# A change to a kernel

A Trainium2 kernel in raw Bass. Each change is traced through the code before it is run; then its result is given, and at the end why.

## The inputs

From the reference program:

~~~python
D_MODEL = 1024
BATCH = 1
SEQ = 1024
DEPTH = 2
DEC_BATCH = 8
DEC_SEQ = 16
PAST_LEN = 1024
CHUNK = 64
Q_BLOCK = 128
N_EVEN = (DEPTH + 1) // 2
N_ODD = DEPTH // 2
DN_ALPHA = (2.0 * DEPTH) ** 0.25
DN_BETA = (8.0 * DEPTH) ** -0.25
LN_EPS = 1e-5
NORM_EPS = 1e-6
ROPE_THETA = 500000.0
MLA_HEADS = 8
MLA_Q_LORA = 256
MLA_KV_LORA = 256
MLA_NOPE = 64
MLA_ROPE = 32
MLA_V = 64
MLA_SCALE = (MLA_NOPE + MLA_ROPE) ** -0.5
RET_HEADS = 8
RET_DK = 64
RET_DV = 64
RET_THETA = 10000.0
GLA_HEADS = 4
GLA_DK = 64
GLA_DV = 128
GLA_LOW_RANK = 16
GLA_GATE_NORM = 16.0
SWA_HEADS = 8
SWA_KV_HEADS = 2
SWA_GROUP = SWA_HEADS // SWA_KV_HEADS
SWA_HD = 64
WINDOW = 128
WINDOW_CHUNKS = WINDOW // CHUNK
SWA_ROT = SWA_HD // 4
SWA_SCALE = SWA_HD ** -0.5
D_FF = 2816
CONV_W = 3
EVEN_SIZES = (MLA_Q_LORA, MLA_KV_LORA, MLA_ROPE, RET_HEADS * RET_DK, RET_HEADS * RET_DK, RET_HEADS * RET_DV, RET_HEADS * RET_DV)
IN_EVEN = sum(EVEN_SIZES)
IN_ODD = sum(ODD_SIZES)
~~~

The reference program's inputs, by name, type and shape:

~~~text
x_prompt: float32 [1, 1024, 1024]
x_sample: float32 [8, 16, 1024]
cache_mla_ckv: float32 [1, 8, 1024, 256]
cache_mla_kpe: float32 [1, 8, 1024, 32]
state_ret: float32 [1, 8, 8, 64, 64]
state_gla: float32 [1, 8, 4, 64, 128]
cache_swa_k: float32 [1, 8, 128, 2, 64]
cache_swa_v: float32 [1, 8, 128, 2, 64]
state_ffn_conv: float32 [2, 8, 2, 5632]
w_in_even: float32 [1, 1024, 2592]
mla_q_norm: float32 [1, 256]
mla_w_uq: float32 [1, 256, 768]
mla_kv_norm: float32 [1, 256]
mla_w_ukv: float32 [1, 256, 1024]
ret_norm: float32 [1, 512]
w_out_even: float32 [1, 1024, 1024]
w_in_odd: float32 [1, 1024, 2320]
gla_w_a2: float32 [1, 16, 256]
gla_b_a: float32 [1, 256]
gla_norm: float32 [1, 512]
swa_sinks: float32 [1, 8]
w_out_odd: float32 [1, 1024, 1024]
ffn_w_up: float32 [2, 1024, 5632]
ffn_conv_w: float32 [2, 3, 5632]
ffn_conv_b: float32 [2, 5632]
ffn_w_down: float32 [2, 2816, 1024]
ln_mix_g: float32 [2, 1024]
ln_mix_b: float32 [2, 1024]
ln_ffn_g: float32 [2, 1024]
ln_ffn_b: float32 [2, 1024]
~~~

## The kernel

This version passes the check below. Parts that the changes do not touch are left out, as marked.

~~~python
from contextlib import contextmanager
import numpy as np
import concourse.bass as bass
from concourse import mybir
F = mybir.dt.float32
R = mybir.dt.float32r
ACT = mybir.ActivationFunctionType
ALU = mybir.AluOpType
AX = mybir.AxisListType
P = 128
D = 1024
KD = D // P
SEQ = 1024
TP = SEQ // P
NT = TP + 1
# ... lines 16 to 26 left out
FF = 2816
NJ = FF // P
# ... lines 29 to 31 left out
class Chain:
    def __init__(self, eng, sem):
        self.eng, self.sem, self.done, self.n, self.i, self.per = eng, sem, 0, 0, None, 0
    def __call__(self, ins):
        self.n += 1
        ins.then_inc(self.sem, 1)
        self.eng.wait_ge(self.sem, self.done + self.n + (0 if self.i is None else self.i * self.per))
    @contextmanager
    def loop(self, count, per):
        self.done, self.n, self.per = self.done + self.n, 0, per
        with self.eng.Fori(0, count) as i:
            self.i = i
            yield i
        assert self.n == per, (str(self.sem), "links in a turn:", self.n)
        self.done, self.n, self.i = self.done + count * per, 0, None
class Ctx:
    def __init__(self, nc, A):
        self.nc, self.A = nc, A
    def sb(self, name, shape, dt=F):
        return self.nc.alloc_sbuf_tensor(name, shape, dt)
    def sem(self, name):
        return self.nc.alloc_semaphore(name=name)
def one(ap, i):
    return ap[bass.ds(i, 1)].squeeze(0)
class Split:
    def __init__(self, c, name, n, width, src, ring=4, raw=None):
# ... lines 58 to 62 left out
        self.w_hi = c.sem(name + "_hi_done")
        self.w_split = [c.sem(f"{name}_split_{e}") for e in ("pool", "dve")]
    def load(self, sp, i=0, ks=None):
# ... lines 66 to 68 left out
    def make_hi(self, act, i=0, ks=None):
        for k in ks or range(self.n):
            act.wait_ge(self.ld[k % self.ring], i * (self.n // self.ring) * 16 + (k // self.ring + 1) * 16)
            self.c.nc.scalar.activation(self.hi[:, k, :], self.raw[:, k % self.ring, :], ACT.Copy).then_inc(self.w_hi, 1)
# ... lines 73 to 75 left out
    def make_lo(self, eng, ops, half, i=0, ks=None):
        for k in ks or range(half, self.n, 2):
            eng.wait_ge(self.w_hi, i * self.n + k + 1)
            ops.tensor_tensor(self.lo[:, k, :], self.raw[:, k % self.ring, :],
                              self.hi[:, k, :].bitcast(F), ALU.subtract).then_inc(self.w_split[half], 1)
# ... lines 81 to 91 left out
        last = mm3(c.nc, out, (c.xTh[:, k, xs], c.xTl[:, k, xs]), (w.hi[:, k, cols], w.lo[:, k, cols]),
                   k == 0, k == KD - 1)
    return last
def phase_latents(c, M):
    nc, A, PS = c.nc, c.A, c.PS
# ... lines 97 to 100 left out
    xl, xh = c.sem("x_chunk_loaded"), c.sem("x_chunk_hi")
    xl = [xl] + [c.sem(f"x_chunk_loaded{k}") for k in range(1, KD)]
    xs_ = c.sem("x_chunk_split")
    ms = c.sem("masks_loaded")
# ... lines 105 to 109 left out
    prj, ev, tr, tev, kp = (c.sem("lat_" + s) for s in ("projected", "evacuated", "transposed", "latT_ready", "kpe_projected"))
    rs_in, rs_out, nd, ld, outs, dch, ach = (c.sem("lat_" + s) for s in
                                       ("squares", "rstd", "normed", "consts", "stored", "dve", "act"))
    with nc.Block() as block:
        @block.sync
        def _(sp):
            for k in range(KD):
                sp.dma_start(raw[:, k, :], A["xT"][:, k * TOK:(k + 1) * TOK]).then_inc(xl[k], 16)
                w.load(sp, ks=(k,))
            sp.dma_start(c.ident[:], A["ident"]).then_inc(ms, 16)
            sp.dma_start(c.masks[:], A["masks"]).then_inc(ms, 16)
            sp.dma_start(nrm[:], A["lat_norm"].partition_broadcast(P)).then_inc(ld, 16)
            sp.dma_start(M.T[64:128, :], A["kpe_tab"]).then_inc(ld, 16)
            sp.wait_ge(nd, 1)
            sp.dma_start(A["o_ckv_p"].rearrange("(t p) c -> p t c", p=P), lat[:, 0:TP, 256:512]).then_inc(outs, 16)
            sp.dma_start(A["o_ckv_s"], lat[:, TP, 256:512]).then_inc(outs, 16)
            sp.wait_ge(kp, 4)
            sp.dma_start(A["o_kpe"], M.KT[64:96, :]).then_inc(outs, 16)
            sp.wait_ge(outs, 48)
            sp.wait_ge(ms, 32)
        @block.gpsimd
        def _(pool):
            w.free_slots(pool)
            w.make_lo(pool, nc.gpsimd, 0)
        @block.tensor
        def _(pe):
            for k in range(KD):
                pe.wait_ge(xs_, k + 1)
                w.wait(pe, k)
                for t in range(WAVE):
                    ts = slice(t * P, (t + 1) * P)
# ... lines 141 to 143 left out
            for t in range(WAVE, NT):
                if t >= 8:
                    pe.wait_ge(ev, t - 7)
                project_tile(c, pe, w, t, PS[:, t % 8, :], slice(0, 512)).then_inc(prj, 1)
# ... lines 148 to 163 left out
        def _(act):
            for k in range(KD):
                act.wait_ge(xl[k], 16)
                nc.scalar.activation(c.xTh[:, k, :], raw[:, k, :], ACT.Copy).then_inc(xh, 1)
                w.make_hi(act, ks=(k,))
            for t in range(NT):
                act.wait_ge(prj, t + 1)
                for s in range(2):
                    if t or s:
                        act.wait_ge(ach, 2 * t + s)
                    nc.scalar.activation(sq[:], PS[:, t % 8, s * 256:(s + 1) * 256], ACT.Square,
                                         accum_out=ss[:, 2 * t + s:2 * t + s + 1]).then_inc(ach, 1)
                nc.scalar.activation(lat[:, t, :], PS[:, t % 8, :], ACT.Copy).then_inc(ev, 1)
            act.wait_ge(rs_in, 1)
            nc.scalar.activation(ss[:], ss[:], ACT.Ln).then_inc(ach, 1)
            act.wait_ge(ach, 2 * NT + 1)
            nc.scalar.activation(ss[:], ss[:], ACT.Exp, scale=-0.5).then_inc(rs_out, 1)
            for t in range(NT):
                act.wait_ge(tr, t + 1)
                nc.scalar.activation(M.latT[:, :, t * P:(t + 1) * P],
                                     PS[:, 6 + t % 2, :].rearrange("p (q n) -> p q n", q=4), ACT.Copy).then_inc(tev, 1)
        @block.vector
        def _(dve):
            link = Chain(dve, dch)
            for k in range(KD):
                dve.wait_ge(xh, k + 1)
                nc.vector.tensor_tensor(c.xTl[:, k, :], raw[:, k, :], c.xTh[:, k, :].bitcast(F), ALU.subtract).then_inc(xs_, 1)
# ... lines 191 to 194 left out
            nc.vector.tensor_scalar(ss[:], ss[:], 1.0 / 256, NORM_EPS, ALU.mult, ALU.add).then_inc(rs_in, 1)
# ... lines 196 to 210 left out
    link(nc.vector.tensor_reduce(out=mx, in_=scores, axis=AX.X, op=ALU.max))
    return nc.vector.tensor_scalar(nm, mx, -scale, None, ALU.mult)
def phase_mla_prompt(c, M):
    nc, A, PS = c.nc, c.A, c.PS
# ... lines 215 to 227 left out
    (wvl, wla, wlb, vp, vr, prj, ca, cd, kcp, ap_, ar, sc, nms, ex, tr, ptd, pta, pv, ow, dch) = (c.sem("mla_" + s) for s in names)
# ... lines 229 to 238 left out
    with nc.Block() as block:
        @block.gpsimd
        def _(pool):
            pool.sem_inc(ap_, 2)
            pool.sem_inc(ow, 1)
        @block.sync
        def _(sp):
            sp.dma_start(M.wuv[:], A["w_uv"]).then_inc(wvl, 16)
            sp.dma_start(M.rows[:], A["mla_rows"]).then_inc(wvl, 16)
            with sp.Fori(0, MLA_H // 2) as r:
                for x in range(2):
                    h = 2 * r + x
                    sp.wait_ge(ap_, h + 1)
                    sp.dma_start(wq[:, x], one(A["w_uq"], h)).then_inc(wl[x], 16)
                    sp.dma_start(wk[:, x], one(A["w_uk"], h)).then_inc(wl[x], 16)
                    sp.dma_start(wkT[:, x], one(A["w_ukT"], h)).then_inc(wl[x], 16)
# ... lines 255 to 338 left out
        def _(act):
            for t in range(TP):
                act.wait_ge(vp, t + 1)
                nc.scalar.activation(V[:, t, :], PS[:, t % 2, :], ACT.Copy).then_inc(vr, 1)
            with act.Fori(0, MLA_H // 2) as r:
# ... lines 344 to 351 left out
                def absorbed(x):
                    act.wait_ge(ap_, 2 * r + x + 3)
                    nc.scalar.activation(M.qabs[:, :, bass.ds(2 * r + x, 1), :].squeeze(2),
                                         PS[:, 7 if x else 5, 0:256].rearrange("p (s n) -> p s n", s=2), ACT.Copy).then_inc(ar, 1)
# ... lines 356 to 365 left out
                for u in range(U):
# ... lines 367 to 373 left out
                    if i >= 4:
                        act.wait_ge(tr, U * r + u + 1)
                        nc.scalar.activation(PTs[:, u % 2, 4:i + 1, :], PS[:, 5, 0:(i - 3) * P].rearrange("p (b n) -> p b n", n=P),
                                             ACT.Copy).then_inc(pta, 1)
# ... lines 378 to 418 left out
def phase_mla_sample(c, M):
    nc, A, PS = c.nc, c.A, c.PS
# ... lines 421 to 433 left out
    (kl0, kl1, ol_, vl, qd, sc, nms, ex, tr, pt, pv, orr, otr, otd, uv, dch) = (c.sem("ms_" + s) for s in names)
    rcd = c.sem("ms_reciprocal")
    kl = (kl0, kl1)
    scored = PS[:, 0:3, :].rearrange("p b n -> p (b n)")[:, 0:NK * P]
    def ge(eng, sem, v):
        if not isinstance(v, int) or v > 0:
            eng.wait_ge(sem, v)
# ... lines 441 to 450 left out
    with nc.Block() as block:
        @block.gpsimd
        def _(pool):
            for started in (otr, otd):
                pool.sem_inc(started, 1)
            pool.dma_start(ckv[:], A["c_ckv"][0]).then_inc(vl, 16)
            with pool.Fori(0, NB - 1) as b:
                pool.wait_ge(pv, b + 1)
                pool.dma_start(ckv[:], one(A["c_ckv"], b + 1)).then_inc(vl, 16)
        @block.sync
        def _(sp):
            sp.dma_start(M.KT[96:97, 0:NB * P], A["mla_own"]).then_inc(ol_, 16)
            def load(b, s):
                sp.dma_start(ckvT[:, s], one(A["c_ckvT"], b)).then_inc(kl[s], 16)
                sp.dma_start(kpeT[s][64:96, 0:PAST], one(A["c_kpeT"], b)).then_inc(kl[s], 16)
            load(0, 0)
            load(1, 1)
            with sp.Fori(0, NB // 2 - 1) as r:
                for s in range(2):
                    sp.wait_ge(sc, 2 * r + s + 1)
                    load(2 * r + 2 + s, s)
# ... lines 472 to 512 left out
        def _(act):
            def step(b, s, now, last1, last2):
                if now:
                    act.wait_ge(nms, b + 1)
                    nc.scalar.activation(Pb[:, s, :], scored, ACT.Exp, bias=nm[:, s:s + 1], scale=MLA_SCALE, accum_out=rs[:, s:s + 1]).then_inc(ex, 1)
                if last1:
                    act.wait_ge(tr, b)
                    nc.scalar.activation(PTs[:, 1 - s, 4:NK, :], PS[:, 4:6, :].rearrange("p b n -> p (b n)")[:, 0:(NK - 4) * P]
                                         .rearrange("p (b n) -> p b n", n=P), ACT.Copy).then_inc(pt, 1)
                if last2:
                    act.wait_ge(otr, b)
                    for q in range(2):
                        last = nc.scalar.activation(olT[:, q, :, bass.ds((b - 2) * ST, ST)],
                                                    PS[:, 7, q * P:(q + 1) * P].rearrange("p (h t) -> p h t", h=MLA_H), ACT.Copy)
                    last.then_inc(otd, 1)
            slots(act, step)
        @block.vector
        def _(dve):
# ... lines 531 to 536 left out
            def step(b, s, now, last1, last2):
                if now:
                    dve.wait_ge(sc, b + 1)
                    nc.vector.tensor_reduce(out=mx[:, s:s + 1], in_=scored, axis=AX.X, op=ALU.max).then_inc(dch, 1)
                    dve.wait_ge(dch, b + 1)
# ... lines 542 to 559 left out
def phase_linear(c, ret, G=None):
    nc, A, PS = c.nc, c.A, c.PS
# ... lines 562 to 594 left out
    (cl, prj, qkr, vgr, tr, qkT, sc, ptr, kv, sr, pv, orr, sti, sto, td, vmr, s0l, outs, s1r, dch, ach, qz, s0f, scr) = (c.sem(f"{tag}_{s}") for s in names)
    sgr = c.sem(tag + "_gate_scaled")
# ... lines 597 to 601 left out
    with nc.Block() as block:
        @block.sync
        def _(sp):
            sp.dma_start(nrm[:], A[tag + "_norm"].partition_broadcast(P)).then_inc(cl, 16)
            if ret:
                sp.dma_start(rC[:], A["ret_cos"]).then_inc(cl, 16)
                sp.dma_start(rS[:], A["ret_sin"]).then_inc(cl, 16)
                sp.dma_start(rp[:], A["ret_pow"]).then_inc(cl, 16)
                sp.dma_start(rG[:], A["ret_decay"]).then_inc(cl, 16)
            w.load(sp)
            def turn(i, more):
# ... lines 613 to 622 left out
                if ret:
                    for h in range(2):
                        sp.dma_start(one(A["o_ret_p"], 2 * i + h), S[64 * h:64 * h + 64, TP % 3, 64 * h:64 * h + 64]).then_inc(outs, 16)
                else:
                    sp.dma_start(one(A["o_gla_p"], i), S[:, TP % 3, :]).then_inc(outs, 16)
                sp.wait_ge(s1r, i + 2)
                if ret:
                    for h in range(2):
                        sp.dma_start(A["o_ret_s"][:, bass.ds(2 * i + h, 1)].squeeze(1).rearrange("b k v -> k b v"),
                                     SN[64 * h:64 * h + 64, :, 64 * h:64 * h + 64]).then_inc(outs, 16)
                else:
                    sp.dma_start(A["o_gla_s"][:, bass.ds(i, 1)].squeeze(1).rearrange("b k v -> k b v"), SN[:]).then_inc(outs, 16)
# ... lines 635 to 637 left out
            sp.wait_ge(outs, 16 * N_OUT * TURNS + 1)
        @block.gpsimd
        def _(pool):
# ... lines 641 to 647 left out
            pool.wait_ge(cl, 80 if ret else 16)
            def turn(i, more):
                pool.wait_ge(vgr, 9 * i + 9)
                for b in range(NB):
                    dst = vm[:, b, :].rearrange("p (h d) -> p h d", h=2) if ret else vm[:, b, :]
# ... lines 653 to 664 left out
        def _(pe):
            with pe.Fori(0, TURNS) as i:
# ... lines 667 to 708 left out
                for s in range(NT + 3):
                    if s < NT:
# ... lines 711 to 715 left out
                        project_tile(c, pe, w, s, PS[:, bank(s), 0:W], slice(0, W), i).then_inc(prj, 1)
# ... lines 717 to 725 left out
        def _(act):
            act.wait_ge(qz, 1)
            w.make_hi(act)
            def turn(i, more):
                act.wait_ge(td, i + 1)
                for s in range(NT + 3):
                    if s < NT:
# ... lines 733 to 735 left out
                        nc.scalar.activation(values(s), src.rearrange("p (h d) -> p h d", h=2) if ret else src, ACT.Copy).then_inc(vgr, 1)
                    if 0 <= s - 1 < NT:
# ... lines 738 to 742 left out
                        if ret:
                            nc.scalar.activation(QK[:, t % 3], PS[:, 2, 0:2 * P].rearrange("p (q n) -> p q n", q=2), ACT.Copy).then_inc(qkT, 1)
                        else:
                            nc.scalar.activation(QK[:, t % 3, 0, :], PS[0:64, 2, 0:P], ACT.Copy)
                            nc.scalar.activation(QK[:, t % 3, 1, :], PS[64:128, 2, 0:P], ACT.Copy).then_inc(qkT, 1)
                    if 0 <= s - 3 < NT:
                        t = s - 3
                        act.wait_ge(pv, 9 * i + t + 1)
                        nc.scalar.activation(os_[:, t, :], PS[:, 5, 0:P], ACT.Copy).then_inc(orr, 1)
# ... lines 752 to 759 left out
        def _(dve):
            link = Chain(dve, dch)
            w.make_lo(dve, nc.vector, 1)
            dve.wait_ge(cl, 80 if ret else 16)
            def turn(i, more):
# ... lines 765 to 785 left out
                def mask_and_state(t):
# ... lines 787 to 801 left out
                    else:
                        dve.wait_ge(kv, 9 * i + 9)
                        dve.wait_ge(s0l, 16 * HH * (i + 1))
                        dve.wait_ge(outs, 16 * N_OUT * i + 1)
# ... lines 806 to 815 left out
                dve.wait_ge(outs, 16 * N_OUT * i + 1)
# ... lines 817 to 848 left out
def phase_gates(c, G):
    nc, A, PS = c.nc, c.A, c.PS
# ... lines 851 to 856 left out
    (cl, prj, gr, on, lg, gt, su, srd, dn, dch, ach, _) = (c.sem("gate_" + s) for s in names)
    with nc.Block() as block:
        @block.sync
        def _(sp):
            sp.dma_start(wa[:], A["w_a2b"]).then_inc(cl, 16)
            w.load(sp)
            sp.wait_ge(cl, 16)
        @block.gpsimd
        def _(pool):
            w.free_slots(pool)
            w.make_lo(pool, nc.gpsimd, 0)
            nc.gpsimd.memset(gaT[:], 1.0).then_inc(on, 1)
        @block.tensor
        def _(pe):
# ... lines 871 to 876 left out
            pe.wait_ge(cl, 16)
# ... lines 878 to 896 left out
        def _(act):
            w.make_hi(act)
            act.wait_ge(on, 1)
            for q in range(3):
                act.wait_ge(prj, q + 1)
                nc.scalar.activation(gaT[0:16, q * GRP:(q + 1) * GRP], PS[0:16, q, 0:GRP], ACT.Copy).then_inc(gr, 1)
            act.wait_ge(lg, 1)
            af = a[:].rearrange("p t n -> p (t n)")
            nc.scalar.activation(af, lgp, ACT.Abs).then_inc(ach, 1)
            act.wait_ge(ach, 1)
            nc.scalar.activation(af, af, ACT.Exp, scale=-1.0).then_inc(ach, 1)
            act.wait_ge(ach, 2)
            nc.scalar.activation(af, af, ACT.Ln, bias=1.0).then_inc(ach, 1)
            act.wait_ge(su, 1)
            eB = G.eB[:].rearrange("p t n -> p (t n)")
            eN = G.eN[:].rearrange("p t n -> p (t n)")
            act.wait_ge(dn, 1)
            nc.scalar.activation(eB, a[:].rearrange("p t n -> p (t n)"), ACT.Exp)
            nc.scalar.activation(eN, a[:].rearrange("p t n -> p (t n)"), ACT.Exp, scale=-1.0)
            nc.scalar.activation(G.dec[:], PS[0:64, 0, 0:96], ACT.Exp)
            nc.scalar.activation(G.decs[:], PS[0:64, 1, 0:32], ACT.Exp)
        @block.vector
        def _(dve):
            link = Chain(dve, dch)
            w.make_lo(dve, nc.vector, 1)
            dve.wait_ge(lg, 1)
            dve.wait_ge(ach, 1)
            gf = g[:].rearrange("p t n -> p (t n)")
            af = a[:].rearrange("p t n -> p (t n)")
            link(nc.vector.tensor_scalar(gf, lgp, 0.0, None, ALU.min))
            dve.wait_ge(ach, 3)
            link(nc.vector.tensor_tensor(gf, gf, af, ALU.subtract))
            nc.vector.tensor_scalar(gf, gf, 1.0 / 16.0, None, ALU.mult).then_inc(gt, 1)
            dve.wait_ge(su, 1)
            nc.vector.tensor_scalar(af, lgp, -80.0, 80.0, ALU.max, ALU.min).then_inc(dn, 1)
def phase_swa(c):
    nc, A, PS = c.nc, c.A, c.PS
# ... lines 934 to 952 left out
    (cl, chl, prj, qkr, vr, tr, qkT, sc, nms, ex, ptt, ptr, pta, pv, ow, outs, dch, cpy, ko) = (c.sem("swa_" + s) for s in names)
# ... lines 954 to 959 left out
    with nc.Block() as block:
        @block.sync
        def _(sp):
            w.load(sp)
            sp.dma_start(tab[:], A["swa_tab"]).then_inc(cl, 16)
            sp.dma_start(sk[:], A["sinks"].partition_broadcast(P)).then_inc(cl, 16)
            sp.dma_start(QT[HD:HD + 8].rearrange("p s h n -> p (s h n)"), A["swa_q_rows"]).then_inc(cl, 16)
            sp.dma_start(KT[HD:HD + 8, :], A["swa_k_rows"]).then_inc(cl, 16)
            sp.dma_start(cK[HD:HD + 8, :], A["swa_c_rows"]).then_inc(cl, 16)
            for n in ("k", "v"):
                sp.dma_start(A[f"o_swa_{n}_old"], A[f"c_swa_{n}_old"]).then_inc(cpy, 16)
            with sp.Fori(0, 2) as i:
                sp.wait_ge(pv, UN * i + 1)
                sp.dma_start(cK[0:HD, :], one(A["c_swa_kT"], i)).then_inc(chl, 16)
                sp.dma_start(cV[:], one(A["c_swa_v"], i)).then_inc(chl, 16)
            sp.wait_ge(outs, 64 + 1)
            sp.wait_ge(cpy, 32)
        @block.gpsimd
        def _(pool):
            for started in (pv, qkT, ow, prj, outs):
                pool.sem_inc(started, 1)
            w.free_slots(pool)
            w.make_lo(pool, nc.gpsimd, 0)
        @block.tensor
        def _(pe):
            with pe.Fori(0, 2) as i:
# ... lines 986 to 1056 left out
                for s in range(SLOTS):
                    if s == 1:
                        pe.wait_ge(cl, 80)
# ... lines 1060 to 1079 left out
        def _(act):
            w.make_hi(act)
            with act.Fori(0, 2) as i:
                act.wait_ge(outs, 32 * i + 1)
# ... lines 1084 to 1095 left out
                for s in range(SLOTS):
                    if s < NT:
                        act.wait_ge(prj, 9 * i + s + 2)
                        nc.scalar.activation(v[:, s, :], PS[:, s % 2, 320:384], ACT.Copy).then_inc(vr, 1)
                    if 0 <= s - 1 < NT:
                        t = s - 1
                        act.wait_ge(tr, 9 * i + t + 1)
                        if t == 0:
                            act.wait_ge(cl, 80)
                        for odd in range(2):
                            nc.scalar.activation(QT[0:HD, slot(t), odd::2, :], PS[64 * odd:64 * odd + 64, 2, 0:2 * P].rearrange("p (q n) -> p q n", q=2), ACT.Copy)
                        nc.scalar.activation(KT[0:HD, t * P:(t + 1) * P], PS[0:64, 3, 0:P], ACT.Copy).then_inc(qkT, 1)
# ... lines 1108 to 1111 left out
                    if s == FIRST:
                        act.wait_ge(ko, 2 * i + 2)
                        act.wait_ge(vr, 9 * i + 9)
                        act.dma_start(one(A["o_swa_k"], i), kro[:]).then_inc(outs, 16)
                        act.dma_start(one(A["o_swa_v"], i), v[:, TP - 1:NT, :]).then_inc(outs, 16)
                    if 0 <= s - FIRST - 1 < 4:
                        n = TP + s - FIRST - 1
                        act.wait_ge(ptt, UN * i + n + 1)
                        nc.scalar.activation(PTs[:, n % 2, 4:NK, :], PS[:, 4:6, :].rearrange("p b n -> p (b n)")[:, 0:(NK - 4) * P]
                                             .rearrange("p (b n) -> p b n", n=P), ACT.Copy).then_inc(pta, 1)
        @block.vector
        def _(dve):
            link = Chain(dve, dch)
            w.make_lo(dve, nc.vector, 1)
            dve.wait_ge(cl, 80)
            with link.loop(2, 104) as i:
                hs = lambda ap: ap.unsqueeze(1).broadcast_to([P, 5, ap.shape[-1]])
                def rotate(t):
                    dve.wait_ge(vr, 9 * i + t + 1)
                    src = PS[:, t % 2, 0:320].rearrange("p (h d) -> p h d", h=5)
                    dst = qk[:, t % 3, :].rearrange("p (h d) -> p h d", h=5)
# ... lines 1133 to 1138 left out
                    if t >= TP - 1:
                        if t == TP - 1:
                            dve.wait_ge(outs, 32 * i + 1)
# ... lines 1142 to 1192 left out
class Norm:
    def __init__(self, c, tag, gain, bias):
# ... lines 1195 to 1200 left out
        self.ep, self.var, self.std, self.rs, self.nd, self.gd, self.xr = (c.sem(tag + s) for s in names)
# ... lines 1202 to 1210 left out
    def root(self, act, t):
        if t == 0:
            act.wait_ge(self.ep, 1)
        act.wait_ge(self.var, t + 1)
        v = self.mv[:, t % 2, 1:2]
        self.nc.scalar.activation(v, v, ACT.Sqrt, bias=self.eps[:]).then_inc(self.std, 1)
# ... lines 1217 to 1222 left out
    def normalise(self, act, t):
        act.wait_ge(self.rs, t + 1)
        x = self.c.XM[:, t, :]
        self.nc.scalar.activation(x, x, ACT.Identity, bias=self.nb[:, t % 2:t % 2 + 1], scale=self.mv[:, t % 2, 1:2]).then_inc(self.nd, 1)
    def scale(self, pool, t):
        pool.wait_ge(self.nd, t + 1)
        x = self.c.XM[:, t, :]
        self.nc.gpsimd.tensor_tensor(x, x, self.gain, ALU.mult).then_inc(self.gd, 1)
    def add_bias(self, dve, t):
        dve.wait_ge(self.gd, t + 1)
        x = self.c.XM[:, t, :]
        self.nc.vector.tensor_tensor(x, x, self.bias, ALU.add).then_inc(self.xr, 1)
def phase_mix_out(c, layer):
    nc, A, PS = c.nc, c.A, c.PS
    tag = f"mo{layer}_"
    w = Split(c, tag + "w", KD, D, lambda i, k: A[f"w_out{layer}"][k])
    xin, gb = w.raw[:, 0:2, :], w.raw[:, 2:4, :]
    norm = Norm(c, tag, gb[:, 0, :], gb[:, 1, :])
# ... lines 1241 to 1244 left out
    (gl, xl, xu, mt, mh, ml, om, xt, xh, xlo, dch) = (c.sem(tag + s) for s in names)
    xl = (xl, c.sem(tag + "x_loaded1"))
    resid = A["x_in"] if layer == 0 else A["x1"]
    flat = lambda a, b: PS[:, a:b, :].rearrange("p b n -> p (b n)")
    with nc.Block() as block:
        @block.sync
        def _(sp):
            w.load(sp)
            for t in range(NT):
                if t < 2:
                    sp.wait_ge(w.w_split[t], 6)
                if t >= 2:
                    sp.wait_ge(xu, t - 1)
                sp.dma_start(xin[:, t % 2, :], resid[t]).then_inc(xl[t % 2], 16)
                if t == 1:
                    for half, n in enumerate(("ln_mix_g", "ln_mix_b")):
                        w.wait(sp, 6 + half)
                        sp.dma_start(gb[:, half, :], A[n][layer].partition_broadcast(P)).then_inc(gl, 16)
        @block.gpsimd
        def _(pool):
            w.free_slots(pool)
            w.make_lo(pool, nc.gpsimd, 0)
            pool.wait_ge(gl, 32)
            for t in range(NT):
                norm.scale(pool, t)
        @block.tensor
        def _(pe):
# ... lines 1272 to 1277 left out
            def x_t(t):
                pe.wait_ge(norm.xr, t + 1)
                if t:
                    pe.wait_ge(xlo, t)
                for k in range(KD):
                    last = nc.tensor.transpose(PS[:, 6 + k // 4, (k % 4) * P:(k % 4 + 1) * P], c.XM[:, t, k * P:(k + 1) * P], c.ident[:])
                last.then_inc(xt, 1)
            mix_t(0)
            for t in range(NT):
# ... lines 1287 to 1289 left out
                for half in range(2):
                    cs = slice(half * 512, half * 512 + 512)
                    for k in range(KD):
                        if t == 0:
                            w.wait(pe, k)
                        last = mm3(nc, PS[:, 2 + 2 * (t % 2) + half, :], (mTh[:, t % 2, k, :], mTl[:, t % 2, k, :]), (w.hi[:, k, cs], w.lo[:, k, cs]),
                                   k == 0, k == KD - 1)
                    if half == 0 and t + 1 < NT:
                        mix_t(t + 1)
                last.then_inc(om, 1)
                if t >= 2:
                    x_t(t - 2)
            x_t(NT - 2)
            x_t(NT - 1)
        @block.scalar
        def _(act):
            def mix_hi(t):
                act.wait_ge(mt, t + 1)
                if t >= 2:
                    act.wait_ge(om, t - 1)
                nc.scalar.activation(mTh[:, t % 2].rearrange("p k n -> p (k n)"), flat(0, 2), ACT.Copy).then_inc(mh, 1)
            def x_hi(t):
                act.wait_ge(xt, t + 1)
                nc.scalar.activation(c.xTh[:, :, t * P:(t + 1) * P], flat(6, 8).rearrange("p (k n) -> p k n", n=P), ACT.Copy).then_inc(xh, 1)
                nc.scalar.activation(c.XM[:, t, :], c.XM[:, t, :], ACT.Copy, scale=ALPHA)
            mix_hi(0)
            w.make_hi(act)
            for t in range(NT):
                if t + 1 < NT:
                    mix_hi(t + 1)
                if t >= 3:
                    x_hi(t - 3)
                norm.root(act, t)
                norm.normalise(act, t)
            for t in range(NT - 3, NT):
                x_hi(t)
        @block.vector
        def _(dve):
            link = Chain(dve, dch)
            norm.set_eps(dve)
            def mix_lo(t):
                dve.wait_ge(mh, t + 1)
                nc.vector.tensor_tensor(mTl[:, t % 2].rearrange("p k n -> p (k n)"), flat(0, 2), mTh[:, t % 2].rearrange("p k n -> p (k n)").bitcast(F),
                                        ALU.subtract).then_inc(ml, 1)
            def x_lo(t):
                dve.wait_ge(xh, t + 1)
                ts = slice(t * P, (t + 1) * P)
                nc.vector.tensor_tensor(c.xTl[:, :, ts], flat(6, 8).rearrange("p (k n) -> p k n", n=P), c.xTh[:, :, ts].bitcast(F),
                                        ALU.subtract).then_inc(xlo, 1)
            mix_lo(0)
            w.make_lo(dve, nc.vector, 1)
            for t in range(NT):
# ... lines 1342 to 1345 left out
                if t >= 1:
                    norm.add_bias(dve, t - 1)
                dve.wait_ge(om, t + 1)
                dve.wait_ge(xl[t % 2], 16 * (t // 2 + 1))
                link(nc.vector.scalar_tensor_tensor(c.XM[:, t, :], xin[:, t % 2, :], ALPHA, flat(2 + 2 * (t % 2), 4 + 2 * (t % 2)), ALU.mult, ALU.add))
                dve.sem_inc(xu, 1)
                norm.stats(dve, link, t)
                norm.rstd(dve, link, t)
            x_lo(NT - 3)
            norm.add_bias(dve, NT - 1)
            x_lo(NT - 2)
            x_lo(NT - 1)
def phase_ffn(c, layer):
    nc, A, PS = c.nc, c.A, c.PS
    tag = f"ff{layer}_"
    wraw = c.sb(tag + "wraw", [P, 2, D])
    whi = c.sb(tag + "whi", [P, 2, KD, P], R)
    wlo = c.sb(tag + "wlo", [P, 2, KD, P], R)
    draw = c.sb(tag + "draw", [P, D])
    dhi = c.sb(tag + "dhi", [P, 2, D], R)
    dlo = c.sb(tag + "dlo", [P, 2, D], R)
    u = c.sb(tag + "u", [P, 2, UW])
    cv = c.sb(tag + "c", [P, 2, UW])
    gf = c.sb(tag + "g", [P, TOK])
    gh = c.sb(tag + "gh", [P, 2, TOK], R)
    gl = c.sb(tag + "gl", [P, 2, TOK], R)
# ... lines 1372 to 1377 stand in the diff
    lab = (la, lb)
    def ge(eng, sem, v):
        if not isinstance(v, int) or v > 0:
            eng.wait_ge(sem, v)
    def chunks(eng, step):
        step(0, 0)
        with eng.Fori(0, (NJ - 2) // 2) as r:
            step(2 * r + 1, 1)
            step(2 * r + 2, 0)
        step(NJ - 1, 1)
    def pick(ap, j):
        return ap[j] if isinstance(j, int) else one(ap, j)
    def cols(j, a, n):
        return slice(j * a, j * a + n) if isinstance(j, int) else bass.ds(j * a, n)
    with nc.Block() as block:
        @block.sync
        def _(sp):
            def step(j, par):
                for ab in range(2):
                    ge(sp, us, 2 * j + ab - 1)
                    sp.dma_start(wraw[:, ab, :], pick(A["w_up"][layer, :, ab], j)).then_inc(lab[ab], 16)
                if isinstance(j, int) and j == 0:
                    sp.dma_start(cw[:], A["conv_w"][layer]).then_inc(cl, 16)
                    sp.dma_start(old[:], A["conv_old"][layer]).then_inc(cl, 16)
# ... lines 1402 to 1410 stand in the diff
                pool.sem_inc(started, 1)
            def split_up(j, ab):
                pool.wait_ge(uh, 2 * j + ab + 1)
                nc.gpsimd.tensor_tensor(wlo[:, ab].rearrange("p k n -> p (k n)"), wraw[:, ab, :],
                                        whi[:, ab].rearrange("p k n -> p (k n)").bitcast(F), ALU.subtract).then_inc(us, 1)
            def step(j, par):
                for ab in range(2):
                    ge(pool, cvd, 2 * j + ab - 1)
                    halo = u[:, ab, US:].rearrange("p (b t) -> p b t", b=NB)[:, :, 0:2]
                    nc.gpsimd.tensor_copy(halo, old[:, ab, cols(j, 16, 16)].rearrange("p (b t) -> p b t", b=NB)).then_inc(hl, 1)
                pool.wait_ge(dh, j + 1)
                nc.gpsimd.tensor_tensor(dlo[:, par, :], draw[:], dhi[:, par, :].bitcast(F), ALU.subtract).then_inc(dsp, 1)
                for ab in range(2):
                    pool.wait_ge(ur, 6 * j + 3 * ab + 3)
                    keep = new[:, ab, cols(j, 18, 18)]
                    nc.gpsimd.tensor_copy(keep[:, 0:2], u[:, ab, SEQ:SEQ + 2])
                    nc.gpsimd.tensor_copy(keep[:, 2:18].rearrange("p (b t) -> p b t", b=NB),
                                          u[:, ab, US:].rearrange("p (b t) -> p b t", b=NB)[:, :, ST:ST + 2]).then_inc(sk, 1)
                    if not isinstance(j, int) or j + 1 < NJ:
                        split_up(j + 1, ab)
                pool.wait_ge(ghd, j + 1)
                nc.gpsimd.tensor_tensor(gl[:, par, :], gf[:], gh[:, par, :].bitcast(F), ALU.subtract).then_inc(gs, 1)
            nc.gpsimd.memset(u[:, :, 0:2], 0.0)
            split_up(0, 0)
# ... lines 1435 to 1440 stand in the diff
                for ab in range(2):
                    pe.wait_ge(us, 2 * j + ab + 1)
                    for q in range(3):
                        ge(pe, ur, 6 * j + 3 * ab + q - 2)
                        xs = slice(q * GRP, (q + 1) * GRP)
                        for k in range(KD):
                            last = mm3(nc, PS[:, q, 0:GRP], (whi[:, ab, k, :], wlo[:, ab, k, :]), (c.xTh[:, k, xs], c.xTl[:, k, xs]),
                                       k == 0, k == KD - 1)
                        last.then_inc(um, 1)
            def down(j, par):
                pe.wait_ge(gs, j + 1)
                pe.wait_ge(dsp, j + 1)
                for t in range(NT):
                    ge(pe, ad, 9 * j + max(t - 1, 0) + 1)
                    a = tuple(g[:, par, t * P:(t + 1) * P] for g in (gh, gl))
                    for half in range(2):
                        cs = slice(half * 512, half * 512 + 512)
                        last = mm3(nc, PS[:, 3 + 2 * ((t + par) % 2) + half, :], a, (dhi[:, par, cs], dlo[:, par, cs]), True, True)
                    last.then_inc(dm, 1)
            up(0)
            with pe.Fori(0, (NJ - 2) // 2) as r:
                up(2 * r + 1)
                down(2 * r, 0)
                up(2 * r + 2)
                down(2 * r + 1, 1)
# ... lines 1466 to 1471 stand in the diff
                act.wait_ge(lab[ab], 16 * j + 16)
                ge(act, um, 6 * j + 3 * ab - 3)
                nc.scalar.activation(whi[:, ab].rearrange("p k n -> p (k n)"), wraw[:, ab, :], ACT.Copy).then_inc(uh, 1)
            def step(j, par):
                act.wait_ge(ld, 16 * j + 16)
                ge(act, dm, 9 * j - 9 + 1)
                nc.scalar.activation(dhi[:, par, :], draw[:], ACT.Copy).then_inc(dh, 1)
                for ab in range(2):
                    ge(act, cvd, 2 * j + ab - 1)
                    ge(act, sk, 2 * j + ab - 1)
                    for q in range(3):
                        act.wait_ge(um, 6 * j + 3 * ab + q + 1)
                        if q < 2:
                            last = nc.scalar.activation(u[:, ab, 2 + q * GRP:2 + (q + 1) * GRP], PS[:, q, 0:GRP], ACT.Copy)
                        else:
                            nc.scalar.activation(u[:, ab, 2 + 2 * GRP:US], PS[:, 2, 0:SEQ - 2 * GRP], ACT.Copy)
                            last = nc.scalar.activation(u[:, ab, US:].rearrange("p (b t) -> p b t", b=NB)[:, :, 2:],
                                                        PS[:, 2, SEQ - 2 * GRP:GRP].rearrange("p (b t) -> p b t", b=NB), ACT.Copy)
# ... lines 1490 to 1493 left out
                    nc.scalar.activation(cv[:, ab, 2:], u[:, ab, 2:], ACT.Identity, bias=cw[:, ab, cols4(j, 3)], scale=cw[:, ab, cols4(j, 2)]).then_inc(c0, 1)
                    if not isinstance(j, int) or j + 1 < NJ:
                        hi_up(j + 1, ab)
                act.wait_ge(cvd, 2 * j + 1)
                nc.scalar.activation(cv[:, 0, 2:], cv[:, 0, 2:], ACT.Silu).then_inc(si, 1)
                act.wait_ge(gr, j + 1)
                nc.scalar.activation(gh[:, par, :], gf[:], ACT.Copy).then_inc(ghd, 1)
            def cols4(j, n):
                return slice(4 * j + n, 4 * j + n + 1) if isinstance(j, int) else bass.ds(4 * j + n, 1)
            hi_up(0, 0)
# ... lines 1504 to 1509 stand in the diff
                return slice(4 * j + n, 4 * j + n + 1) if isinstance(j, int) else bass.ds(4 * j + n, 1)
            def conv(j, ab):
                dve.wait_ge(c0, 2 * j + ab + 1)
                nc.vector.scalar_tensor_tensor(cv[:, ab, 2:], u[:, ab, 1:UW - 1], cw[:, ab, col4(j, 1)], cv[:, ab, 2:], ALU.mult, ALU.add).then_inc(dch, 1)
                dve.wait_ge(dch, 2 * j + ab + 1)
                nc.vector.scalar_tensor_tensor(cv[:, ab, 2:], u[:, ab, 0:UW - 2], cw[:, ab, col4(j, 0)], cv[:, ab, 2:], ALU.mult, ALU.add).then_inc(cvd, 1)
            def gate(j):
                dve.wait_ge(si, j + 1)
                dve.wait_ge(cvd, 2 * j + 2)
# ... lines 1519 to 1522 left out
            def add(j, t, par):
                dve.wait_ge(dm, 9 * j + t + 2)
                b = 3 + 2 * ((t + par) % 2)
                nc.vector.tensor_tensor(c.XM[:, t, :], c.XM[:, t, :], PS[:, b:b + 2, :].rearrange("p b n -> p (b n)"), ALU.add).then_inc(ad, 1)
            def step(j, par):
                conv(j, 0)
                for t in range(NT):
                    add(j - 1, t, 1 - par)
                conv(j, 1)
                gate(j)
            conv(0, 0)
            conv(0, 1)
            gate(0)
            with dve.Fori(0, (NJ - 2) // 2) as r:
                step(2 * r + 1, 1)
                step(2 * r + 2, 0)
            conv(NJ - 1, 0)
            conv(NJ - 1, 1)
            add(NJ - 2, 0, 0)
            add(NJ - 2, 1, 0)
# ... lines 1543 to 1610 stand in the diff
    pass
def build(nc, A, mask_columns, stages=99):
    c = Ctx(nc, A)
    c.at = mask_columns
    c.xTh = c.sb("xT_hi", [P, KD, TOK], R)
    c.xTl = c.sb("xT_lo", [P, KD, TOK], R)
    c.XM = c.sb("x_or_mix", [P, NT, D])
    c.ident = c.sb("ident", [P, P])
    c.PS = nc.alloc_psum_tensor("psum", [P, 8, 512], F)
    c.masks = c.sb("masks", list(A["masks"].shape))
    def run(phase, *args):
        with nc.cleanup_on_exit():
            phase(c, *args)
    with nc.cleanup_on_exit():
# ... lines 1625 to 1629 left out
        run(phase_latents, M)
        M.rows = c.sb("mla_rows", list(A["mla_rows"].shape))
        M.qabs = c.sb("q_abs", [P, 2, MLA_H, P])
        M.qpe = c.sb("q_pe", [P, MLA_H, P])
        M.wuv = c.sb("w_uv", [P, 2, 512])
        if stages > 1:
            run(phase_mla_prompt, M)
        if stages > 2:
            run(phase_mla_sample, M)
    if stages > 3:
        run(phase_linear, True)
    if stages > 4:
# ... lines 1642 to 1649 stand in the diff
            G.eB = c.sb("gla_eB", [P, NT, 256])
            G.eN = c.sb("gla_eN", [P, NT, 256])
            G.dec = c.sb("gla_dec", [64, 96])
            G.decs = c.sb("gla_decs", [64, 32])
            run(phase_gates, G)
            run(phase_linear, False, G)
    if stages > 8:
        run(phase_swa)
# ... lines 1658 to 1664 stand in the diff
    return np.cos(ang).astype(np.float32), np.sin(ang).astype(np.float32)
def constants():
    tok = np.arange(P)
    pos = np.concatenate([np.arange(SEQ), np.tile(PAST + np.arange(ST), NB)])
    stream = tok // ST
    out = {"ident": np.eye(P, dtype=np.float32)}
    m = {}
    tri = (tok[:, None] <= tok[None, :]).astype(np.float32)
    m["TRI"] = tri
# ... lines 1674 to 1694 left out
    for e in range(2):
        for half in range(2):
            qr[2 * e + half, e] = tok // 64 == half
# ... lines 1698 to 1714 left out
    for kind, (local, length) in enumerate(((tok, P), (tok % ST, ST))):
# ... lines 1716 to 1724 left out
def layout(x):
    f = {n: np.asarray(a) for n, a in x.items()}
    out = {}
    xs = np.concatenate([f["x_prompt"].reshape(SEQ, D), f["x_sample"].reshape(P, D)])
    out["x_in"] = xs.reshape(NT, P, D)
# ... lines 1730 to 1734 left out
    parts = [we[:, 544 + 512 * n:544 + 512 * (n + 1)].reshape(D, 4, P) for n in range(4)]
# ... lines 1736 to 1803 left out
def kernel(**inputs):
# ... lines 1805 to 1809 left out
    A = {n[3:]: nc.dram_tensor(n, a.shape, mybir.dt.from_np(a.dtype), kind="ExternalInput").ap() for n, a in arrays.items()}
    for n, shape in OUTPUTS.items():
        A[n] = nc.dram_tensor(n, shape, F, kind="ExternalOutput").ap()
    A["x1"] = nc.dram_tensor("x_between_layers", (NT, P, D), F, kind="Internal").ap()
# ... lines 1814 to 1816 left out
~~~

## The check

Each version is built for the chip and then run in the instruction-level simulator with its race detector on. The run must end, and the outputs must be finite and agree with the reference within bounds. A version can fail by a data race, a semaphore race, a deadlock, NaN or inf, wrong values, a read of memory that it has not written, or a refusal by the build. The simulator fills memory that was never written with NaN and refuses most reads of bytes that still belong to an earlier tile. The race detector takes semaphore waits and drains, with what follows from them, as order. Queue order serves between TensorE's matmuls and transposes, except in the row-tile case below; on another engine it does not order a compute instruction's write after an earlier compute instruction's read, whatever the distance. It also counts as data races, when nothing orders them, two engines on one PSUM bank and 32-partition quadrant, reads included; two matmuls from different row tiles of one tiling mode into one bank and quadrant; and two Pool instructions in which different Q7 cores both read or both write the same 16 partitions, the cores being counted from each operand's start partition. A wait on an engine's compute instruction covers its earlier compute instructions. Most reads of SBUF or PSUM bytes last written under another tensor's name are refused, padding included.

## Change 1, to the kernel above

~~~diff
--- before.py
+++ after.py
@@ -1372,6 +1372,12 @@
     cw = c.sb(tag + "cw", [P, 2, NJ * 4])
     old = c.sb(tag + "old", [P, 2, NJ * 16])
     new = c.sb(tag + "new", [P, 2, NJ * 18])
+    gb = wraw
+    norm = Norm(c, tag, gb[:, 0, :], gb[:, 1, :])
+    gbl, xt, xh, xlo, nch = (c.sem(tag + s) for s in ("gb_loaded", "x_transposed", "xT_hi", "xT_ready", "dve_norm"))
+    dst = A["x1"] if layer == 0 else A["o_y"]
+    more = layer == 0
+    x_bank = PS[:, 0:2, :].rearrange("p b n -> p (b n)").rearrange("p (k n) -> p k n", n=P)
     names = ("consts", "a_loaded", "b_loaded", "d_loaded", "up_hi", "up_split", "d_hi", "d_split", "up_done", "u_ready", "c0_ready", "conv_done",
              "halo_ready", "state_kept", "silu_done", "g_ready", "g_hi", "g_split", "down_done", "added", "stored", "dve")
     (cl, la, lb, ld, uh, us, dh, dsp, um, ur, c0, cvd, hl, sk, si, gr, ghd, gs, dm, ad, outs, dch) = (c.sem(tag + s) for s in names)
@@ -1402,9 +1408,15 @@
                 ge(sp, dsp, j)
                 sp.dma_start(draw[:], pick(A["w_down"][layer], j)).then_inc(ld, 16)
             chunks(sp, step)
+            sp.wait_ge(us, 2 * NJ)
+            for half, n in enumerate(("ln_ffn_g", "ln_ffn_b")):
+                sp.dma_start(gb[:, half, :], A[n][layer].partition_broadcast(P)).then_inc(gbl, 16)
             sp.wait_ge(sk, 2 * NJ)
             sp.dma_start(A["o_conv"][layer], new[:]).then_inc(outs, 16)
-            sp.wait_ge(outs, 16)
+            for t in range(NT):
+                sp.wait_ge(norm.xr, t + 1)
+                sp.dma_start(dst[t], c.XM[:, t, :]).then_inc(outs, 16)
+            sp.wait_ge(outs, 16 * (NT + 1))
         @block.gpsimd
         def _(pool):
             for started in (ad, dm):
@@ -1435,6 +1447,9 @@
             split_up(0, 1)
             pool.wait_ge(cl, 32)
             chunks(pool, step)
+            pool.wait_ge(gbl, 32)
+            for t in range(NT):
+                norm.scale(pool, t)
         @block.tensor
         def _(pe):
             def up(j):
@@ -1466,6 +1481,14 @@
             up(NJ - 1)
             down(NJ - 2, 0)
             down(NJ - 1, 1)
+            if more:
+                for t in range(NT):
+                    pe.wait_ge(norm.xr, t + 1)
+                    if t:
+                        pe.wait_ge(xlo, t)
+                    for k in range(KD):
+                        last = nc.tensor.transpose(PS[:, k // 4, (k % 4) * P:(k % 4 + 1) * P], c.XM[:, t, k * P:(k + 1) * P], c.ident[:])
+                    last.then_inc(xt, 1)
         @block.scalar
         def _(act):
             def hi_up(j, ab):
@@ -1504,6 +1527,13 @@
             hi_up(0, 1)
             act.wait_ge(cl, 32)
             chunks(act, step)
+            for t in range(NT + 3):
+                if more and t >= 3:
+                    act.wait_ge(xt, t - 2)
+                    nc.scalar.activation(c.xTh[:, :, (t - 3) * P:(t - 2) * P], x_bank, ACT.Copy).then_inc(xh, 1)
+                if t < NT:
+                    norm.root(act, t)
+                    norm.normalise(act, t)
         @block.vector
         def _(dve):
             def col4(j, n):
@@ -1543,68 +1573,19 @@
             gate(NJ - 1)
             for t in range(2, NT):
                 add(NJ - 2, t, 0)
-            for t in range(NT):
-                add(NJ - 1, t, 1)
-def phase_ffn_norm(c, layer):
-    nc, A, PS = c.nc, c.A, c.PS
-    tag = f"fn{layer}_"
-    gb = c.sb(tag + "gb", [P, 2, D])
-    norm = Norm(c, tag, gb[:, 0, :], gb[:, 1, :])
-    names = ("consts", "x_transposed", "xT_hi", "xT_ready", "dve", "stored")
-    (cl, xt, xh, xlo, dch, outs) = (c.sem(tag + s) for s in names)
-    dst = A["x1"] if layer == 0 else A["o_y"]
-    flat = lambda a, b: PS[:, a:b, :].rearrange("p b n -> p (b n)")
-    more = layer == 0
-    with nc.Block() as block:
-        @block.sync
-        def _(sp):
-            sp.dma_start(gb[:, 0, :], A["ln_ffn_g"][layer].partition_broadcast(P)).then_inc(cl, 16)
-            sp.dma_start(gb[:, 1, :], A["ln_ffn_b"][layer].partition_broadcast(P)).then_inc(cl, 16)
-            for t in range(NT):
-                sp.wait_ge(norm.xr, t + 1)
-                sp.dma_start(dst[t], c.XM[:, t, :]).then_inc(outs, 16)
-            sp.wait_ge(outs, 16 * NT)
-        @block.gpsimd
-        def _(pool):
-            pool.wait_ge(cl, 32)
-            for t in range(NT):
-                norm.scale(pool, t)
-        if more:
-            @block.tensor
-            def _(pe):
-                for t in range(NT):
-                    pe.wait_ge(norm.xr, t + 1)
-                    if t >= 2:
-                        pe.wait_ge(xlo, t - 1)
-                    for k in range(KD):
-                        last = nc.tensor.transpose(PS[:, 2 * (t % 2) + k // 4, (k % 4) * P:(k % 4 + 1) * P], c.XM[:, t, k * P:(k + 1) * P], c.ident[:])
-                    last.then_inc(xt, 1)
-        @block.scalar
-        def _(act):
-            for t in range(NT + 3):
-                if more and t >= 3:
-                    s = t - 3
-                    act.wait_ge(xt, s + 1)
-                    nc.scalar.activation(c.xTh[:, :, s * P:(s + 1) * P], flat(2 * (s % 2), 2 * (s % 2) + 2).rearrange("p (k n) -> p k n", n=P),
-                                         ACT.Copy).then_inc(xh, 1)
-                if t < NT:
-                    norm.root(act, t)
-                    norm.normalise(act, t)
-        @block.vector
-        def _(dve):
-            link = Chain(dve, dch)
+            link = Chain(dve, nch)
             norm.set_eps(dve)
             for t in range(NT + 3):
                 if t < NT:
+                    add(NJ - 1, t, 1)
+                    dve.wait_ge(ad, 9 * (NJ - 1) + t + 2)
                     norm.stats(dve, link, t)
                 if 2 <= t < NT + 2:
                     norm.add_bias(dve, t - 2)
                 if more and t >= 3:
-                    s = t - 3
-                    ts = slice(s * P, (s + 1) * P)
-                    dve.wait_ge(xh, s + 1)
-                    nc.vector.tensor_tensor(c.xTl[:, :, ts], flat(2 * (s % 2), 2 * (s % 2) + 2).rearrange("p (k n) -> p k n", n=P),
-                                            c.xTh[:, :, ts].bitcast(F), ALU.subtract).then_inc(xlo, 1)
+                    ts = slice((t - 3) * P, (t - 2) * P)
+                    dve.wait_ge(xh, t - 2)
+                    nc.vector.tensor_tensor(c.xTl[:, :, ts], x_bank, c.xTh[:, :, ts].bitcast(F), ALU.subtract).then_inc(xlo, 1)
                 if t < NT:
                     norm.rstd(dve, link, t)
 class Bag:
@@ -1642,8 +1623,6 @@
         run(phase_mix_out, 0)
     if stages > 5:
         run(phase_ffn, 0)
-    if stages > 6:
-        run(phase_ffn_norm, 0)
     if stages > 7:
         with nc.cleanup_on_exit():
             G = Bag()
@@ -1658,7 +1637,6 @@
     if stages > 9:
         run(phase_mix_out, 1)
         run(phase_ffn, 1)
-        run(phase_ffn_norm, 1)
 def rope_angles(pos, dim, theta):
     inv = (np.float32(1.0) / (np.float32(theta) ** (np.arange(0, dim, 2, dtype=np.float32) / np.float32(dim)))).astype(np.float32)
     ang = pos.astype(np.float32)[:, None] * inv[None, :]
~~~

### Trace

1. Hunks in order.
 - Setup: `gb = wraw`; a `Norm` under the `ff` tag; semaphores `gbl, xt, xh, xlo, nch`; `dst`; `more`; `x_bank` over PSUM banks 0 and 1.
 - Sync: waits `us` at 2*NJ, loads gain and bias into `gb`, keeps the `o_conv` store, then stores nine `XM` tiles on `norm.xr`. The last `outs` wait becomes 160.
 - Pool: waits `gbl` 32, then nine `norm.scale`.
 - TensorE: with `more`, after `down(NJ - 1, 1)`, nine groups of eight transposes into banks 0 and 1.
 - ScalarE: after `chunks`, a loop of NT + 3 = 12 trips: `xTh` copy, `root`, `normalise`.
 - VectorE: `phase_ffn_norm` goes, and `add(NJ - 1, t, 1)` moves inside the norm loop, with a wait on `ad`.
 - build: both `phase_ffn_norm` runs are removed.

2. The `gb` load. Is `wraw` still being read when the gain arrives? NJ = 2816/128 = 22, so the wait is `us` >= 44. `split_up` is the only printed incrementer of `us`, once per (j, ab), which is 44 in all. `us` is not in the Pool's list `(ad, dm)` of started semaphores. Each `split_up` first waits `uh` at 2*j + ab + 1, so the ScalarE read in `hi_up` is finished too. Both readers of the last contents are covered, and the name of the tensor is unchanged. Pool reads the gain after `gbl` >= 32, the full sum of two DMAs. The bias is read on VectorE after `gd`, which follows on Pool. This closes.

3. PSUM banks 0 and 1. `up` writes banks 0 to 2 (`PS[:, q, 0:GRP]`) and `down` writes 3 to 6 (`3 + 2*((t + par) % 2) + half`). The transposes overlap only the banks of `up`. The last ScalarE reads of those banks precede its norm work on its queue, and the first transpose waits `norm.xr` >= 1, which follows `gd`, which follows `nd` from ScalarE. A wait on an engine's later compute instruction covers its earlier compute instructions. Between tiles, transpose t waits `xlo` >= t, the VectorE read of tile t-1, which itself waited `xh`. No race appears here.

4. `xTh` and `xTl` overwrites. Every `up` matmul precedes the transposes on TensorE, whose matmuls start and complete in program order, as the Trainium skill's TensorE page states. `xt` >= 1 therefore covers the readers of the old values. Closed.

5. Counts of `ad`. Pool starts it at 1. Chunks 0 to 20 give 21*9 = 189 adds: `step` does j-1 for j = 1 to 20, and the remainder is `add(NJ - 2, ...)` for t = 0, 1 and then 2 to 8. Before the norm loop `ad` is 190. After `add(21, t, 1)` it is 191 + t. The new wait asks 9*21 + t + 2 = 191 + t, so it covers the add just issued before `stats` reads `XM`. Correct.

6. Does the moved add still feed `down(NJ - 1, 1)` in time? TensorE runs `down(21, 1)` whole before any transpose. Its trip t waits `ge(pe, ad, 9*21 + max(t-1, 0) + 1)`.
 - t = 0 and t = 1: 190, met once chunk 20 is added.
 - t = 2: 191, needs the add of tile 0.
 - t = 5: 194, needs the add of tile 3.
 - t = 6: 195, needs the add of tile 4.
 - t = 8: 197, needs the add of tile 6.
 Two bank pairs alternate, so TensorE can be at most two tiles ahead of the adds.

7. The VectorE loop by hand, layer 0, `more` true.
 - t = 0: add 0 (`dm` >= 191), `ad` 191, `stats(0)`, `rstd(0)`.
 - t = 1: add 1, `ad` 192, `stats(1)`, `rstd(1)`.
 - t = 2: add 2, `ad` 193, `stats(2)`, `add_bias(0)` on `gd` >= 1, `rstd(2)`. ScalarE did `root(0)` and `normalise(0)`, and Pool scaled, so this passes; `xr` becomes 1.
 - t = 3: add 3, `ad` 194, `stats(3)`, `add_bias(1)`; then `more and t >= 3` holds and the line `dve.wait_ge(xh, t - 2)` asks `xh` >= 1.
 The add of tile 4 comes only in trip t = 4, after that wait.

8. Who raises `xh` to 1? ScalarE in its trip t = 3: `act.wait_ge(xt, t - 2)` asks `xt` >= 1, then the copy increments `xh`. ScalarE's trips 0 to 2 can finish: they need `var` and `rs` of tiles 0 to 2, all supplied before VectorE's trip 3. So ScalarE stands at `xt` >= 1.

9. Who raises `xt` to 1? Only the transposes' `last.then_inc(xt, 1)`, which sit on TensorE behind `down(NJ - 1, 1)`. That call stands at its t = 6, waiting `ad` >= 195, while `ad` is 194. The increment to 195 is the add of tile 4, behind VectorE's wait on `xh`. Could any other line raise `ad`? The printed increments are Pool's start of 1 and `add`; the count in step 5 uses all of them. Could `xh` or `xt` start above zero? Both are new here, and `sem_inc` at the start goes over `(ad, dm)` only. So the ring is VectorE on `xh`, ScalarE on `xt`, TensorE on `ad`, back to VectorE.

10. Is it dependent on timing? No. TensorE cannot reach t = 6 before add 4, VectorE cannot issue add 4 before `xh` 1, and each engine keeps its own program order. The old code ran all nine adds of chunk 21 before the norm phase, so no such ring existed. In layer 1 `more` is false, the `xh` wait is absent, and the ring would not form, but layer 0 runs first.

11. Remaining places. The sync tail stores on `xr` and ends with `outs` >= 160, one `o_conv` plus nine tiles, matching the issues. The `Norm` tensors' sizes and semaphore names are in left-out lines; they are small per-partition statistics, and the large `gb` reuses `wraw`. The operands are legal: transposes write PSUM, ScalarE and VectorE read PSUM, and Pool touches SBUF only. Nothing printed fails ahead of the ring.

12. Weighing. The buffer reuse, the banks and the counts all close. The interleaving of the last chunk's adds with the `xTl` split, while the transposes queue behind the last `down`, makes a three-engine cycle that is certain on every schedule in layer 0: VectorE at t = 3, ScalarE at t = 3, TensorE at tile 6. The forecast is a hang.

Verdict before the run: it deadlocks (chance of passing: 3 in 100).

### Result

The version deadlocked.

~~~text
DeadlockException: Deadlock detected!
simulate(): machine quiescent with 61 timeline(s) still parked — deadlock:
  core 0 I-5273: parked on SemWait { wait: SyncWait { sync_type: semaphore, id: 106, ant_name: Some("ff0_x_ready"), wait_mode: sem_ge_imm, wait_value: Some(3), wait_reg: None }, receive_overhead_ns: 0 }
  core 0 I-5488: parked on SemWait { wait: SyncWait { sync_type: semaphore, id: 104, ant_name: Some("ff0_normed"), wait_mode: sem_ge_imm, wait_value: Some(4), wait_reg: None }, receive_overhead_ns: 35 }
  core 0 I-6431: parked on SemWait { wait: SyncWait { sync_type: semaphore, id: 131, ant_name: Some("ff0_added"), wait_mode: sem_ge_imm, wait_value: Some(195), wait_reg: None }, receive_overhead_ns: 29 }
[cut]
~~~

## Trying a fix

Step 9 found this ring: `ff0_added` at 195 is its TensorE wait. `ff0_normed` at 4 and `ff0_x_ready` at 3 are `scale(3)` and the third store, starved by it. Both `xh` and `xt` waits must follow the add of tile 6, which `down` needs for 197; delaying both keeps the interleaving.

~~~diff
--- before.py
+++ after.py
@@ -1528,8 +1528,8 @@
             act.wait_ge(cl, 32)
             chunks(act, step)
-            for t in range(NT + 3):
-                if more and t >= 3:
-                    act.wait_ge(xt, t - 2)
-                    nc.scalar.activation(c.xTh[:, :, (t - 3) * P:(t - 2) * P], x_bank, ACT.Copy).then_inc(xh, 1)
+            for t in range(NT + 7):
+                if more and t >= 7:
+                    act.wait_ge(xt, t - 6)
+                    nc.scalar.activation(c.xTh[:, :, (t - 7) * P:(t - 6) * P], x_bank, ACT.Copy).then_inc(xh, 1)
                 if t < NT:
                     norm.root(act, t)
@@ -1576,5 +1576,5 @@
             link = Chain(dve, nch)
             norm.set_eps(dve)
-            for t in range(NT + 3):
+            for t in range(NT + 7):
                 if t < NT:
                     add(NJ - 1, t, 1)
@@ -1583,7 +1583,7 @@
                 if 2 <= t < NT + 2:
                     norm.add_bias(dve, t - 2)
-                if more and t >= 3:
-                    ts = slice((t - 3) * P, (t - 2) * P)
-                    dve.wait_ge(xh, t - 2)
+                if more and t >= 7:
+                    ts = slice((t - 7) * P, (t - 6) * P)
+                    dve.wait_ge(xh, t - 6)
                     nc.vector.tensor_tensor(c.xTl[:, :, ts], x_bank, c.xTh[:, :, ts].bitcast(F), ALU.subtract).then_inc(xlo, 1)
                 if t < NT:
~~~

Adds 0 to 6 now precede every wait on `xt` or `xh`, so `ad` reaches 197 and `down(NJ - 1, 1)` ends. Sixteen trips still split tiles 0 to 8. Statistics buffers keep their order through `rstd` and `add_bias`, as layer 1 did without the `xh` wait. The bank handoff is unchanged. A race in the left-out `stats` or `rstd` lines, hidden by the hang, is the main remaining risk. Chance of passing: 88 in 100.

The patched version passed the check.

The run confirms that the ring is gone. The patch cures it; the patched version was not run on a chip. "Both `xh` and `xt` waits must follow the add of tile 6" holds for `xh`, while the transposes stand behind `down(NJ - 1, 1)`; for `xt` it is too strict, since a ScalarE wait at the head of its trip 6, after `normalise` of tile 5, holds up nothing that the add of tile 6 needs. Tile 0's split, moved from trip 3 to trip 7, now comes after adds 4 to 7 on VectorE instead of before them; trip 6 would do. The forecast's order of the statistics buffers rested on left-out lines.

## Why change 1 failed

The rule comes from the code: each engine's stream stops at an unmet wait, so no engine may wait for work that is queued behind a wait on its own later instructions. Here the transposes are queued behind all of `down(NJ - 1, 1)`, which needs adds up to tile 6, while VectorE waits for the first transposes, through `xh`, ahead of its add of tile 4. In the kernel before change 1, all nine adds of chunk 21 ended before a separate norm phase. A chip would hang too (not run).

The trace in hindsight. The forecast was right. Steps 6 to 9 decided it, and they hold. Step 11's view of the `Norm` sizes, and the claims that the printed increments are all, rest on left-out lines; the parked value 195 supports the `ad` count. No second fault was named, and the passing run showed none. The reuse of `wraw` for gain and bias and of banks 0 and 1 for the transposes stands unchanged in the patched version.

To carry over. When two phases are merged so that a consumer's loop interleaves with the last producers, follow each wait round the engines with real counts, and check that no engine's needed increment is queued behind work that waits on the loop's later trips.
